# A change to a kernel

A Trainium2 kernel in Tile for eight cores. Each change is traced through the code before it is run; then its result is given, and at the end why.

## The inputs

From the reference program:

~~~python
D_MODEL = 1024
BATCH = 1
SEQ = 1024
DEPTH = 1
D_MIX = D_MODEL
D_HGRN = D_MIX // 2
D_CONV = D_MIX - D_HGRN
HGRN_HEAD_DIM = 128
HGRN_HEADS = D_HGRN // HGRN_HEAD_DIM
CHUNK = 64
CONV_WIDTH = 31
CONV_PAD = CONV_WIDTH // 2
N_IN = 5 * D_HGRN + 2 * D_CONV
PEER_HEADS = 8
PEER_KEYS = 128
PEER_EXPERTS = PEER_KEYS * PEER_KEYS
PEER_TOPK = 16
PEER_DKEY = 256
PEER_HALF = PEER_DKEY // 2
PEER_BLOCK = 128
EPS = 1e-6
kernel_name = 'hgrn2_conformer_peer_hybrid_encoder'
_drawn_inputs = setup_float32
def setup_float32(seed: int = 0) -> dict:
    key = jax.random.key(0)
    ks = jax.random.split(key, 24)
    nrm = jax.random.normal
    f32 = jnp.float32
    Dm = D_MODEL
    return {
        'x': nrm(ks[0], (BATCH, SEQ, Dm), f32),
        'c': nrm(ks[1], (BATCH, Dm), f32),
        'ada_w': nrm(ks[2], (DEPTH, Dm, 6 * Dm), f32) * (0.5 * Dm ** -0.5),
        'ada_b': nrm(ks[3], (DEPTH, 6 * Dm), f32) * 0.02,
        'norm_mix_g': 1.0 + 0.05 * nrm(ks[4], (DEPTH, Dm), f32),
        'w_in': nrm(ks[5], (DEPTH, Dm, N_IN), f32) * Dm ** -0.5,
        'lb_gamma_fwd': 0.1 * nrm(ks[6], (DEPTH + 1, D_HGRN), f32),
        'lb_gamma_bwd': 0.1 * nrm(ks[7], (DEPTH + 1, D_HGRN), f32),
        'hgrn_norm_g': 1.0 + 0.05 * nrm(ks[8], (DEPTH, D_HGRN), f32),
        'conv_w': nrm(ks[9], (DEPTH, CONV_WIDTH, D_CONV), f32) * CONV_WIDTH ** -0.5,
        'conv_b': 0.02 * nrm(ks[10], (DEPTH, D_CONV), f32),
        'conv_ln_g': 1.0 + 0.05 * nrm(ks[11], (DEPTH, D_CONV), f32),
        'conv_ln_b': 0.02 * nrm(ks[12], (DEPTH, D_CONV), f32),
        'w_out': nrm(ks[13], (DEPTH, D_MIX, Dm), f32) * D_MIX ** -0.5,
        'norm_ffn_g': 1.0 + 0.05 * nrm(ks[14], (DEPTH, Dm), f32),
        'peer_wq': nrm(ks[15], (DEPTH, Dm, PEER_HEADS * PEER_DKEY), f32) * Dm ** -0.5,
        'peer_keys1': nrm(ks[16], (DEPTH, PEER_KEYS, PEER_HALF), f32) * PEER_HALF ** -0.5,
        'peer_keys2': nrm(ks[17], (DEPTH, PEER_KEYS, PEER_HALF), f32) * PEER_HALF ** -0.5,
        'peer_u': nrm(ks[18], (DEPTH, PEER_EXPERTS, Dm), f32) * Dm ** -0.5,
        'peer_v': nrm(ks[19], (DEPTH, PEER_EXPERTS, Dm), f32),
        'final_ada_w': nrm(ks[20], (Dm, 2 * Dm), f32) * (0.5 * Dm ** -0.5),
        'final_ada_b': 0.02 * nrm(ks[21], (2 * Dm,), f32),
        'final_norm_g': 1.0 + 0.05 * nrm(ks[22], (Dm,), f32),
    }
def setup_float32(seed=0):
    import zlib
    import numpy as np
    out = dict(_drawn_inputs(seed))
    spreads = {}
    factors = {'norm_mix_g': 2.798,
     'lb_gamma_fwd': 8.0,
     'lb_gamma_bwd': 8.0,
     'hgrn_norm_g': 3.813,
     'conv_b': 16.163,
     'conv_ln_g': 11.946,
     'conv_ln_b': 29.683,
     'norm_ffn_g': 3.073}
    for name, (base, spread) in spreads.items():
        noise = np.random.default_rng([zlib.crc32(name.encode()), seed]).standard_normal(out[name].shape)
        drawn = base * np.exp(spread * noise) if base else spread * noise
        out[name] = __import__('jax').numpy.asarray(drawn.astype(out[name].dtype))
    for name, factor in factors.items():
        out[name] = (out[name] * factor).astype(out[name].dtype)
    return out
def setup_inputs():
    return {k: jnp.asarray(v).astype(jnp.bfloat16) for k, v in setup_float32(0).items()}
~~~

## The kernel

This version passes the check below. Parts that the changes do not touch are left out, as marked.

~~~python
import numpy as np
import ml_dtypes
import concourse.bass as bass
import concourse.tile as tile
from concourse import mybir
from concourse.kernels.custom_comms.mesh import tile_mesh_einops_device
F32 = mybir.dt.float32
BF = mybir.dt.bfloat16
I32 = mybir.dt.int32
ALU = mybir.AluOpType
ACT = mybir.ActivationFunctionType
AX = mybir.AxisListType
# ... lines 13 to 15 left out
EPS = 1e-6
# ... lines 17 to 27 left out
def kernel(tc, ins, outs):
# ... lines 29 to 73 left out
    with es:
# ... lines 75 to 79 left out
        def pt(name):
            return psT.tile([128, 1024], BF, tag="t", name=name)
        def pf2(name):
            return psA.tile([128, 2048], BF, tag="f", name=name, bufs=1)
# ... lines 84 to 91 left out
        nc.vector.memset(epsb[:], EPS)
# ... lines 93 to 105 left out
        fp = front.enter_context(tc.sbuf_pool(name="front", bufs=1))
        fp2 = front.enter_context(tc.sbuf_pool(name="front2", bufs=2))
        def rsqrt(dst, src):
            n, w = src.shape
            nc.gpsimd.tensor_scalar(dst, src, EPS, None, ALU.add)
            nc.gpsimd.tensor_tensor(dst, dst, mhalf[0:n, 0:w], ALU.pow)
        def rsqrt_dve(dst, src):
            n, w = src.shape
            v, y, u = [fp.tile([128, 8], F32, name="nt", tag=f"nt{j}")[0:n, 0:w] for j in range(3)]
            nc.vector.tensor_scalar(v, src, EPS, None, ALU.add)
            nc.vector.tensor_scalar(u.bitcast(I32), v.bitcast(I32), 1, None, ALU.logical_shift_right)
            nc.vector.tensor_scalar(y.bitcast(I32), u.bitcast(I32), -1.0, float(0x5f3759df), ALU.mult, ALU.add)
            for it in range(3):
                nc.vector.tensor_mul(u, y, y)
                nc.vector.tensor_mul(u, u, v)
                nc.vector.tensor_scalar(u, u, -0.5, 1.5, ALU.mult, ALU.add)
                nc.vector.tensor_mul(dst if it == 2 else y, y, u)
        def rsqrt_act(dst, src):
            n = src.shape[0]
            nc.scalar.activation(dst, src, ACT.Ln, bias=epsb[0:n])
            nc.scalar.activation(dst, dst, ACT.Exp, scale=-0.5)
# ... lines 127 to 143 left out
        fadaw = fp.tile([128, 8, 256], BF, name="fadaw", tag="h3")
# ... lines 145 to 151 left out
        for i in range(8):
            if i >= 4:
                late.append(i)
                continue
# ... lines 156 to 180 left out
        tp = pf2("tpv")
# ... lines 182 to 197 left out
        tp = pf2("tpa")
# ... lines 199 to 211 left out
        def square(i):
            acc = ssx[i // 2][:, i % 2:i % 2 + 1]
            if i in (2, 3):
                nc.vector.tensor_tensor_reduce(junk2[:], xs[:, i, :], xs[:, i, :], 1.0 / D, 0.0, ALU.mult, ALU.add, acc)
            else:
                nc.scalar.activation(junk[:], xs[:, i, :], ACT.Square, scale=1.0 / 32, accum_out=acc)
# ... lines 218 to 220 left out
        def xtr(i):
            tp = pt("tpx")
# ... lines 223 to 231 left out
        def build_dg(m, a, b):
            W, n = slice(a, b), b - a
            nc.gpsimd.affine_select(out=dgs[m // 2][:, m % 2, W, :],
                                    in_=cwv[:, m, W].unsqueeze(2).broadcast_to([128, n, 128]),
# ... lines 236 to 254 left out
        nc.vector.tensor_copy(keys[0:1, :, 0:1], ssx[0][0:1, 0:1].unsqueeze(1).broadcast_to([1, 2, 1]))
# ... lines 256 to 262 left out
        tp = pf2("tpc")
# ... lines 264 to 266 left out
        tpv = pt("tpv")
# ... lines 268 to 279 left out
        A1 = fp.tile([128, 8], F32, name="A1")
        nc.vector.scalar_tensor_tensor(A1[:], modC[:, 8:16], 1.0, col[:, 0:8], ALU.add, ALU.mult)
        wgc = persist.tile([128, 8, 1536], BF, name="wgc", tag="wgc")
        nc.vector.tensor_copy(wgc[0:1, 0, 0:1], A1[0:1, 0:1])
# ... lines 284 to 286 left out
        nc.vector.tensor_copy(cmask[0:1, 0:1], A1[0:1, 0:1])
        nc.sync.dma_start(out=cmask[:], in_=cm_d[:, :])
        un0 = persist.tile([128, 4, 1024], BF, name="un0", tag="ws")
        nc.vector.tensor_copy(un0[0:1, 0, 0:1], A1[0:1, 0:1])
        nc.sync.dma_start(out=un0[:], in_=ins["peer_u"][0][0:512, :].rearrange("(c p) d -> p c d", p=128))
        B1 = modC[:, 0:8]
        B1b = fp.tile([128, 8], BF, name="B1b")
        nc.vector.tensor_copy(B1b[:], B1)
        for j in range(2, 4):
            if j == 3:
                build_dg(0, 0, 10)
            rsqrt(rsx[j][:], ssx[j][:])
        xevac(0, tps[0], nc.vector.tensor_copy)
        xevac(1, tps[1], nc.vector.tensor_copy)
        tps = [xtr(2), xtr(3)]
        xscale(4)
        lbd = fp.tile([128, 4], F32, name="lbd")
        lb = fp.tile([128, 1], F32, name="lb")
        omlb = fp.tile([128, 1], F32, name="omlb")
        nomlb = fp.tile([128, 1], F32, name="nomlb")
        nc.vector.tensor_sub(lbd[:, 0:1], col[:, 8:9], col[:, 9:10])
        nc.vector.tensor_sub(lbd[:, 1:2], col[:, 10:11], col[:, 11:12])
        nc.vector.tensor_sub(lbd[:, 2:3], lbd[:, 1:2], lbd[:, 0:1])
        nc.vector.scalar_tensor_tensor(lbd[:, 3:4], lbd[:, 2:3], flags[:, 0:1], lbd[:, 0:1], ALU.mult, ALU.add)
        nc.scalar.activation(lb[:], lbd[:, 3:4], ACT.Sigmoid)
        nc.scalar.activation(omlb[:], lbd[:, 3:4], ACT.Sigmoid, scale=-1.0)
        xevac(2, tps[0], nc.scalar.copy)
        xevac(3, tps[1], nc.scalar.copy)
        warm(3, smask[:])
        tps = [xtr(4), xtr(5)]
        xscale(6)
        wz = fp.tile([128, 8, 128], BF, name="wz", tag="bba")
        wqs = fp.tile([128, 8, 128], BF, name="wqs", tag="bbb")
        for k in range(8):
            nc.vector.tensor_scalar(wz[:, k, :], wh[:, 1, k, :], A1[:, k:k + 1], None, ALU.mult)
        xevac(4, tps[0], nc.scalar.copy)
        xevac(5, tps[1], nc.vector.tensor_copy)
        pzs = {}
        def zproj(hf):
# ... lines 326 to 333 stand in the diff
        nc.vector.tensor_scalar(nomlb[:], omlb[:], -1.0, None, ALU.mult)
        wv = fp.tile([128, 8, 128], BF, name="wv", tag="c1")
        bz = fp.tile([128, 4], F32, name="bz")
        ps = pa("pb1")
        for j in range(2):
            for k in range(8):
                nc.tensor.matmul(ps[:, j:j + 1], lhsT=wh[:, j, k, :], rhs=B1b[:, k:k + 1], start=(k == 0), stop=(k == 7))
        nc.vector.tensor_copy(bz[:, 0:2], ps[:, 0:2])
        nc.vector.tensor_scalar(bz[:, 2:4], ps[:, 0:2], 0.5, None, ALU.mult)
        sso = fp.tile([128, 4], F32, name="sso")
        nc.gpsimd.memset(sso[:], 1.0)
        hoT = fp.tile([128, 8, 160], BF, name="hoT")
        ab = fp.tile([128, 2, 8, 2], F32, name="ab")
        for j, v in enumerate((A1[:], B1)):
            for e in range(2):
                nc.gpsimd.tensor_scalar(ab[:, j, :, e], v, flags[:, 1 + e:2 + e], None, ALU.mult)
        for k in range(8):
            nc.gpsimd.tensor_scalar(wv[:, k, :], wh[:, 2, k, :], A1[:, k:k + 1], None, ALU.mult)
        HS = [slice(0, 512), slice(512, 1024)]
        g1bc = fp.tile([128, 1024], BF, name="g1bc")
        g1d = fp.tile([128, 8, 128], BF, name="g1d", tag="abc")
        g1p = []
        def spread(hf):
            ps = pa("pbc")
            for kk in range(4):
                nc.tensor.matmul(ps[:, kk * 128:(kk + 1) * 128], lhsT=ones[:], rhs=g1d[:, hf * 4 + kk, :], start=True, stop=True)
            g1p.append(ps)
        def sso_squares():
            nc.scalar.activation(junk[:], xo[:], ACT.Square, scale=1.0 / 32, accum_out=sso[:, 0:1])
            nc.scalar.activation(junk[0:32, :], xh[:], ACT.Square, scale=1.0 / 32, accum_out=sso[0:32, 1:2])
            rsqrt(sso[:, 2:4], sso[:, 0:2])
        sg = fp.tile([128, 1024], F32, name="sg", tag="h1")
        qz = fp.tile([128, 1024], F32, name="qz", tag="h3")
        kf = fp.tile([128, 1024], BF, name="kf", tag="r5")
        logf = fp.tile([128, 1024], F32, name="logf", tag="h2")
        for hf in range(2):
            if hf == 1:
                sso_squares()
                zproj(1)
            nc.scalar.activation(sg[:, HS[hf]], pzs[hf][:], ACT.Sigmoid, bias=bz[:, 1:2])
            nc.vector.tensor_scalar(kf[:, HS[hf]], sg[:, HS[hf]], nomlb[:], omlb[:], ALU.mult, ALU.add)
            if hf == 0:
                nc.vector.tensor_tensor(g1d[:], ident[:].unsqueeze(1).broadcast_to([128, 8, 128]),
                                        modC[:, 16:24].unsqueeze(2).broadcast_to([128, 8, 128]), ALU.mult)
                for k in range(8):
                    nc.vector.tensor_scalar(wqs[:, k, :], wh[:, 0, k, :], A1[:, k:k + 1], None, ALU.mult)
        nc.scalar.preload_act_table_set("natural_log_exp_and_others")
        for hf in range(2):
            nc.scalar.activation(logf[:, HS[hf]], sg[:, HS[hf]], ACT.Ln, scale=omlb[:], bias=lb[:])
        for b in range(2):
            spread(b)
            nc.scalar.copy(g1bc[:, HS[b]], g1p[b][:])
        bvt = fp.tile([128, 128], BF, name="bvt")
        ps = pa("pb2")
        for k in range(8):
            nc.tensor.matmul(ps[:, 0:128], lhsT=B1b[:, k:k + 1].broadcast_to([128, 128]), rhs=wh[:, 2, k, :],
# ... lines 390 to 393 left out
        xnh = fp.tile([32, 1024], BF, name="xnh", tag="r2")
# ... lines 395 to 408 left out
        def scan_b(hf):
            nc.vector.tensor_tensor_scan(bb[:, HS[hf]], smask[:], logf[:, HS[hf]], 0.0, ALU.mult, ALU.add)
# ... lines 411 to 416 left out
        def queries_act(hf, ps):
            nc.scalar.activation(qz[:, HS[hf]], ps[:], ACT.Tanh, scale=0.5, bias=bz[:, 2:3])
            nc.scalar.activation(qh[:, HS[hf]], ps[:], ACT.Identity, scale=0.5, bias=bz[:, 2:3])
        def queries_mul(hf):
            nc.vector.scalar_tensor_tensor(qf[:, HS[hf]], qz[:, HS[hf]], 1.0, qh[:, HS[hf]], ALU.add, ALU.mult)
# ... lines 422 to 438 left out
        def mk_bl(hf, eng):
            eng.tensor_tensor(bl[:, N8[hf], :], b3[:, N8[hf], 63:64].broadcast_to([128, 8, 64]), b3[:, N8[hf], :], ALU.subtract)
        def mk_bm(hf, eng):
            eng.tensor_tensor(bm[:, N8[hf], :], b3[:, N8[hf], :], b3[:, N8[hf], 31:32].broadcast_to([128, 8, 64]), ALU.subtract)
        def exp_state(hf):
            nc.scalar.activation(e4[:, HS[hf]], blf[:, HS[hf]], ACT.Exp)
            nc.scalar.activation(an[hf][:], b3[:, N8[hf], 63], ACT.Exp)
        def exp_1(hf):
            nc.scalar.activation(e1[:, HS[hf]], bmf[:, HS[hf]], ACT.Exp)
        def exp_2(hf):
            nc.scalar.activation(e2[:, HS[hf]], bmf[:, HS[hf]], ACT.Exp, scale=-1.0)
        def exp_3(hf):
            nc.scalar.activation(e3[:, HS[hf]], bb[:, HS[hf]], ACT.Exp)
        def mk_ku(hf):
            nc.vector.tensor_mul(ku[:, HS[hf]], kf[:, HS[hf]], e4[:, HS[hf]])
        def tr_ku(hf):
            tp = pt("tku")
# ... lines 456 to 462 left out
        def mk_abc(hf):
            nc.gpsimd.tensor_copy(abc[:, :, 1:8], an[hf][:, 1:8].unsqueeze(1).broadcast_to([128, 128, 7]))
# ... lines 465 to 472 left out
        def scan_s(hf, pu):
            if hf == 1:
                nc.vector.scalar_tensor_tensor(pu[:, :, 0], Sb0[:].rearrange("p (d n) -> p d n", n=8)[:, :, 7], an[1][:, 0:1],
                                               pu[:, :, 0], ALU.mult, ALU.add)
            nc.vector.tensor_tensor_scan((Sb0, Sb1)[hf][:], abc[:].rearrange("p d n -> p (d n)"),
                                         pu[:].rearrange("p d n -> p (d n)"), 0.0, ALU.mult, ALU.add)
        def mk_rel(hf):
            H, N = HS[hf], N8[hf]
            nc.vector.tensor_mul(qr[:, H], qf[:, H], e1[:, H])
# ... lines 482 to 484 left out
        def mk_qe(hf):
            nc.vector.tensor_mul(qe[:, HS[hf]], qf[:, HS[hf]], e3[:, HS[hf]])
# ... lines 487 to 495 left out
        def scores_mask(hf, ps):
            nc.vector.copy_predicated(sT[:, hf * 4:(hf + 1) * 4, :], cmask[:].unsqueeze(1).broadcast_to([128, 4, 128]), ps[:].rearrange("p (i t) -> p i t", i=4))
        def outputs(hf, eng):
            ps = pa("po")
            for i in range(4):
                t = hf * 4 + i
                nc.tensor.matmul(ps[:, i * 128:(i + 1) * 128], lhsT=vv[:, t, :], rhs=sT[:, t, :], start=True, stop=False)
                for j in range(0 if t else 1, 2):
                    n = 2 * t + j
                    nc.tensor.matmul(ps[:, i * 128 + j * 64:i * 128 + (j + 1) * 64], lhsT=SbS[(n - 1) // 8][:, :, (n - 1) % 8],
# ... lines 506 to 513 left out
        cyb = fp.tile([128, 4, 128], BF, name="cyb")
        def gate_mm(ps, ms):
            for m in ms:
                for k in range(8):
                    nc.tensor.matmul(ps[:, m * 128:(m + 1) * 128], lhsT=wg[:, k, m * 128:(m + 1) * 128],
                                     rhs=hoT[:, k, 16:144], start=(k == 0), stop=(k == 7))
        def gate_act(ps):
            nc.scalar.activation(gs[:], ps[:].rearrange("p (m t) -> p m t", m=4), ACT.Tanh, scale=0.5)
        def gate_mul(ps):
            nc.vector.scalar_tensor_tensor(sgate[:], gs[:], 1.0, ps[:].rearrange("p (m t) -> p m t", m=4), ALU.add, ALU.mult)
        def conv_in_mm(m):
            pz = pa("pca")
            for k in range(8):
                nc.tensor.matmul(pz[:, 160:320], lhsT=wc[:, k, 512 + m * 128:512 + (m + 1) * 128],
                                 rhs=hoT[:, k, :], start=(k == 0), stop=(k == 7))
            for k in range(8):
                nc.tensor.matmul(pz[:, 0:160], lhsT=wc[:, k, m * 128:(m + 1) * 128],
                                 rhs=hoT[:, k, :], start=(k == 0), stop=(k == 7))
            return pz
        def conv_in_mul(m, pz):
            csg = fp2.tile([128, 160], F32, name="csg")
            nc.scalar.activation(csg[:], pz[:, 160:320], ACT.Tanh, scale=0.5)
            nc.vector.scalar_tensor_tensor(hc[m][:], csg[:], 1.0, pz[:, 0:160], ALU.add, ALU.mult)
        def conv(m):
            pc = pa("pcv")
            for w in range(31):
                nc.tensor.matmul(pc[:, 0:128], lhsT=dgs[m // 2][:, m % 2, w, :], rhs=hc[m][:, w + 1:w + 129],
                                 start=(w == 0), stop=(w == 30))
            nc.scalar.activation(cyb[:, m, :], pc[:, 0:128], ACT.Identity, bias=col2[:, 20 + m:21 + m])
            nc.scalar.activation(cy[:, m, :], pc[:, 0:128], ACT.Identity, bias=col2[:, 20 + m:21 + m])
        pv0 = values(0)
        scan_b(0)
        mk_bl(0, nc.vector)
        scan_b(1)
        exp_state(0)
# ... lines 549 to 558 stand in the diff
        tp0 = tr_ku(0)
# ... lines 560 to 579 stand in the diff
        nc.gpsimd.memset(abc[:, :, 0], 0.0)
        nc.gpsimd.memset(zz[:, 0, :, 32:64], 0.0)
        nc.gpsimd.memset(zz[:, 1, :, 0:32], 0.0)
        nc.gpsimd.memset(zz[:, 2, :, 0:32], 0.0)
        mk_abc(0)
        mk_bl(1, nc.gpsimd)
        mk_bm(1, nc.gpsimd)
# ... lines 587 to 593 stand in the diff
        mk_rel(0)
        mk_qe(0)
        mk_abc(1)
        pv1 = values(1)
        exp_1(1)
        exp_2(1)
        exp_3(1)
        queries_mul(1)
        mk_rel(1)
        vcopy(1, pv1)
        tp1 = tr_ku(1)
        cp_ku(1, tp1)
        ps0 = scores_mm(0)
        scores_mask(0, ps0)
        pz0 = conv_in_mm(0)
        pu1 = updates(1)
        ps1 = scores_mm(1)
        mk_qe(1)
        scores_mask(1, ps1)
        scan_s(1, pu1)
        conv_in_mul(0, pz0)
        osend = fp.tile([128, 8, 128], BF, name="osend", tag="r5")
        outputs(0, nc.scalar.copy)
        pz1 = conv_in_mm(1)
        conv_in_mul(1, pz1)
        pg = pa("pg")
        gate_mm(pg, range(4))
        gate_act(pg)
        outputs(1, nc.vector.tensor_copy)
        pz2 = conv_in_mm(2)
        build_dg(2, 0, 16)
        build_dg(2, 16, 31)
        build_dg(3, 0, 16)
        wo = persist.tile([128, 8, 1024], BF, name="wo", tag="w16", bufs=3)
        for a in range(2):
            nc.sync.dma_start(out=wo[:, a * 4:(a + 1) * 4, :], in_=w_out[a * 512:(a + 1) * 512, :].rearrange("(k p) c -> p k c", p=128))
        orecv = fp.tile([128, 8, 128], BF, name="orecv", tag="r2")
# ... lines 631 to 633 left out
        def u_transpose(c, act):
            un = un0[:, c, :] if c < 4 else un1[:, c - 4, :]
            tp = pt("tu")
            for k in range(8):
                nc.tensor.transpose(tp[:, k * 128:(k + 1) * 128], un[:, k * 128:(k + 1) * 128], ident[:])
            eng = nc.scalar.copy if act else nc.vector.tensor_copy
            eng(uT[:, c, :, :], tp[:].rearrange("p (k t) -> p k t", k=8))
        col2 = fp.tile([128, 32], F32, name="col2")
        tp = pt("tpc")
        nc.tensor.transpose(tp[:, 0:32], vec2[:], ident[0:32, 0:32])
        conv_in_mul(2, pz2)
        gate_mul(pg)
        nc.vector.tensor_copy(col2[:], tp[:, 0:32])
        for k in (4, 5):
            nc.vector.tensor_mul(wo[:, k, :], wo[:, k, :], g1bc[:])
        fng = persist.tile([128, 8], F32, name="fng")
        nc.vector.tensor_copy(fng[:], col2[:, 8:16])
        hng = fp.tile([128, 4], F32, name="hng")
        nc.vector.tensor_scalar(hng[:], col2[:, 16:20], 0.5, None, ALU.mult)
        hgb = fp.tile([128, 8], F32, name="hgb")
        nc.vector.tensor_scalar(hgb[:], col2[:, 24:32], 0.5, None, ALU.mult)
        A2 = fp.tile([128, 8], F32, name="A2")
        nc.vector.scalar_tensor_tensor(A2[:], modC[:, 32:40], 1.0, col2[:, 0:8], ALU.add, ALU.mult)
        pz3 = conv_in_mm(3)
        conv_in_mul(3, pz3)
        conv(0)
        for k in range(4):
            nc.gpsimd.tensor_tensor(wo[:, k, :], wo[:, k, :], g1bc[:], ALU.mult)
        of = fp.tile([128, 4, 128], F32, name="of", tag="h1")
        osq = fp.tile([128, 4, 128], BF, name="osq", tag="r1")
        oT = fp.tile([128, 8, 128], BF, name="oT", tag="e1")
        ol = fp.tile([128, 512], F32, name="ol", tag="h2")
        for m in range(4):
            nc.vector.tensor_add(of[:, m, :], orecv[:, m, :], orecv[:, 4 + m, ::-1])
        wqt = [persist.tile([128, 8, 1024], BF, name=f"wq{j}", tag="w16", bufs=3) for j in range(2)]
        un1 = persist.tile([128, 12, 1024], BF, name="un1", tag="wgc")
        def load_wq(j):
            nc.vector.tensor_copy(wqt[j][0:1, 0, 0:1], of[0:1, 0, 0:1])
            nc.sync.dma_start(out=wqt[j][:], in_=wq[:, j * 1024:(j + 1) * 1024].rearrange("(k p) c -> p k c", p=128))
# ... lines 673 to 680 stand in the diff
        nc.tensor.matmul(pon[:], lhsT=ones[:], rhs=osq[:].rearrange("p m t -> p (m t)"), start=True, stop=True)
        nc.scalar.preload_act_table_set("natural_log_exp_and_others")
        rsqrt_act(ol[:], pon[:])
        for m in range(4):
            nc.vector.scalar_tensor_tensor(of[:, m, :], of[:, m, :], hng[:, m:m + 1], sgate[:, m, :], ALU.mult, ALU.mult)
        for k in (6, 7):
            nc.vector.tensor_mul(wo[:, k, :], wo[:, k, :], g1bc[:])
        conv(2)
        nc.vector.tensor_mul(oT[:, 0:4, :], of[:], ol[:].rearrange("p (m t) -> p m t", m=4))
        for j in range(2):
            tp = pt("tpk")
            nc.tensor.transpose(tp[:, 0:128], keys[:, j, :], ident[:])
            nc.vector.tensor_copy(keysT[:, j, :], tp[:, 0:128])
        conv(3)
        load_wq(1)
        load_un1(1)
        pm = pa("pmu")
        for m in range(4):
            nc.tensor.matmul(pm[:, 0:128], lhsT=ones[:], rhs=cyb[:, m, :], start=(m == 0), stop=(m == 3))
        pmix = [pa("pmix0"), pa("pmix1")]
        for hf in range(2):
            nc.tensor.matmul(pmix[hf][:], lhsT=ident[:], rhs=xo[:, HS[hf]], start=True, stop=False)
        cd = fp.tile([128, 4, 128], F32, name="cd", tag="r3")
        nc.vector.scalar_tensor_tensor(cd[:], pm[:, 0:128].unsqueeze(1).broadcast_to([128, 4, 128]), -1.0 / 512, cy[:],
                                       ALU.mult, ALU.add)
        csq = fp.tile([128, 4, 128], BF, name="csq", tag="r5")
        nc.scalar.activation(csq[:], cd[:], ACT.Square, scale=512.0 ** -0.5)
        u_transpose(0, 0)
        pv2 = pa("pvar")
        for m in range(4):
            nc.tensor.matmul(pv2[:, 0:128], lhsT=ones[:], rhs=csq[:, m, :], start=(m == 0), stop=(m == 3))
        crs = fp.tile([128, 128], F32, name="crs")
        rsqrt_act(crs[:], pv2[:, 0:128])
        nc.scalar.preload_act_table_set("exp_and_others")
        for hf in range(2):
            for k in range(4):
                nc.tensor.matmul(pmix[hf][:], lhsT=oT[:, k, :], rhs=wo[:, k, HS[hf]], start=False, stop=False)
        nc.vector.tensor_tensor(cd[:], cd[:], crs[:].unsqueeze(1).broadcast_to([128, 4, 128]), ALU.mult)
        cs = fp.tile([128, 4, 128], F32, name="cs", tag="e2")
        for m in range(4):
            nc.scalar.activation(cs[:, m, :], cd[:, m, :], ACT.Tanh, scale=hgb[:, m:m + 1], bias=hgb[:, 4 + m:5 + m])
        cl = fp.tile([128, 4, 128], F32, name="cl", tag="c1")
        for m in range(4):
            nc.vector.tensor_scalar(cl[:, m, :], cd[:, m, :], hgb[:, m:m + 1], hgb[:, 4 + m:5 + m], ALU.mult, ALU.add)
        for a in range(2):
            M = slice(2 * a, 2 * a + 2)
# ... lines 727 to 742 stand in the diff
        th2 = [pt("th2a"), pt("th2b")]
        for k in range(8):
            nc.tensor.transpose(th2[k // 4][:, k % 4 * 128:(k % 4 + 1) * 128], hnb[k // 4][:, k % 4 * 128:(k % 4 + 1) * 128], ident[:])
        for k in range(4):
            nc.vector.tensor_scalar(hn2T[0][:, k, :], th2[0][:, k * 128:(k + 1) * 128], A2[:, k:k + 1], modC[:, 24 + k:25 + k], ALU.mult, ALU.add)
            nc.scalar.activation(hn2T[1][:, k, :], th2[1][:, k * 128:(k + 1) * 128], ACT.Identity, scale=A2[:, 4 + k:5 + k],
                                 bias=modC[:, 28 + k:29 + k])
# ... lines 750 to 756 stand in the diff
        for hf in range(2):
            tile_mesh_einops_device(tc, hall[:, hf], hn2T[hf][:], repeat="R p k t -> S p R k t", replica_groups=RG)
        qa = tc.manual_schedule(engines={PE, SCA})
        qa.__enter__()
        skey = persist.tile([128, 16, 128], F32, name="skey", tag="ws")
        def queries(m4):
            ps = pa("pqy")
            for j in range(4):
                m = m4 * 4 + j
                for k in range(8):
                    nc.tensor.matmul(ps[:, j * 128:(j + 1) * 128], lhsT=wqt[m // 8][:, k, (m % 8) * 128:(m % 8 + 1) * 128],
                                     rhs=hn2T[k // 4][:, k % 4, :], start=(k == 0), stop=(k == 7))
            qTb = fp2.tile([128, 512], BF, name="qTb")
            nc.scalar.copy(qTb[:], ps[:])
            return qTb
        def key_scores(m4, qTb):
            ps2 = pa("psy")
            for j in range(4):
                m = m4 * 4 + j
                nc.tensor.matmul(ps2[:, j * 128:(j + 1) * 128], lhsT=qTb[:, j * 128:(j + 1) * 128],
                                 rhs=keysT[:, m % 2, :], start=True, stop=True)
            nc.vector.scalar_tensor_tensor(
                skey[:, m4 * 4:(m4 + 1) * 4, :].bitcast(I32), ps2[:].rearrange("p (j n) -> p j n", j=4).bitcast(I32),
                -128, iotai[:].unsqueeze(1).broadcast_to([128, 4, 128]), ALU.bitwise_and, ALU.bitwise_or)
        qTb = queries(0)
        for m4 in range(1, 4):
            qn = queries(m4)
            key_scores(m4 - 1, qTb)
            qTb = qn
        key_scores(3, qTb)
        vts = []
        nc.gpsimd.tensor_copy(sel[0:1, 0, 0:1], hall[0:1, 1, 0, 0, 0:1])
        nc.sync.dma_start(out=sel[:], in_=sel_d[:, :, :])
        for a in range(2):
# ... lines 791 to 807 left out
        r2 = rng[:].rearrange("p (h s) -> p h s", s=2)
        rs = pp.tile([128, 8], F32, name="rs")
        nc.vector.tensor_add(rs[:], r2[:, :, 0], r2[:, :, 1])
# ... lines 811 to 816 left out
        nc.vector.tensor_tensor(dif[:], tops[:], tops[:, :, 15:16].broadcast_to([128, 16, 16]), ALU.subtract)
        qi = pp.tile([128, 16, 16], I32, name="qi")
        nc.vector.tensor_tensor(dif[:].rearrange("p (h s) j -> p h (s j)", s=2),
                                dif[:].rearrange("p (h s) j -> p h (s j)", s=2),
                                ri[:].unsqueeze(2).broadcast_to([128, 8, 32]), ALU.mult)
        nc.vector.tensor_scalar(qi[:], dif[:], BASEQ / 2, None, ALU.add)
# ... lines 823 to 828 left out
        for h in range(8):
            cand = pp2.tile([128, 16, 16], I32, name="cand", tag="oa")
            nc.gpsimd.tensor_tensor(cand[:], pk[:, 2 * h, :].unsqueeze(2).broadcast_to([128, 16, 16]),
                                    pk[:, 2 * h + 1, :].unsqueeze(1).broadcast_to([128, 16, 16]), ALU.add)
# ... lines 833 to 845 left out
        nc.vector.tensor_tensor(sc[:], slq[:], slq[:, :, 0:1].broadcast_to([128, 8, 16]), ALU.subtract)
        nc.vector.tensor_tensor(sc[:], sc[:], rs[:].unsqueeze(2).broadcast_to([128, 8, 16]), ALU.mult)
        slT = pp.tile([128, 3, 128], BF, name="slT")
        ex = pp.tile([128, 8, 16], F32, name="ex")
        def routing_end():
# ... lines 851 to 855 left out
            nc.vector.tensor_tensor(slots[:, 2, :, :], ex[:], zr[:].unsqueeze(2).broadcast_to([128, 8, 16]), ALU.mult)
            nc.vector.tensor_copy(slots[:, 0, :, :], sl1[:])
            nc.vector.tensor_copy(slots[:, 1, :, :], sl2[:])
            tp = pt("tsl")
# ... lines 860 to 867 left out
        def w_build(step):
# ... lines 869 to 873 left out
            def bc16(j):
                return slT[:, j, tt0:tt0 + 16].unsqueeze(1).broadcast_to([128, 128, 16])
# ... lines 876 to 892 left out
        def spread_all(dst, src):
            dg = pp2.tile([128, 8, 128], BF, name="dg8", tag="oa")
            nc.vector.tensor_tensor(dg[:], ident[:].unsqueeze(1).broadcast_to([128, 8, 128]),
                                    src.unsqueeze(2).broadcast_to([128, 8, 128]), ALU.mult)
# ... lines 897 to 902 left out
        nc.vector.scalar_tensor_tensor(gfc[:], modC[:, 56:64], 1.0, fng[:], ALU.add, ALU.mult)
        for hf in range(2):
            for c in range(16):
                if hf == 0 and c < 6:
                    u_transpose(c + 10, 1)
                ps = pa("pact")
                for k in range(8):
                    nc.tensor.matmul(ps[:], lhsT=uT[:, c, k, :],
                                     rhs=hall[:, k // 4, hf * 4:(hf + 1) * 4, k % 4, :], start=(k == 0), stop=(k == 7))
                nc.scalar.activation(Ag[:, c, :, hf * 4:(hf + 1) * 4, :],
                                     ps[:].rearrange("p (R q t) -> p q R t", R=4, q=8), ACT.Gelu)
                if hf == 0 and c == 10:
                    nc.scalar.activation(ex[:], sc[:], ACT.Exp)
                if hf == 0 and c == 12:
                    routing_end()
                if hf == 0 and c in (13, 14, 15):
                    spread_all(*((g2bc, modC[:, 40:48]), (gfbc, gfc[:]), (fshbc, modC[:, 48:56]))[c - 13])
                step = 16 * hf + c - 15
                if 0 <= step < 16 and step % 2 == 0:
                    w_build(step // 2)
        qa.__exit__(None, None, None)
        groups = [(0, 4), (4, 7), (7, 8)]
        ss3 = pp.tile([128, 4], F32, name="ss3")
        ym = tc.manual_schedule(engines={PE, SCA})
        ym.__enter__()
        outv = out[0].rearrange("(r p) d -> p r d", p=128)
        pfins = {}
        def group_start(g):
            rows = slice(groups[g][0] * 16, groups[g][1] * 16)
            np_ = rows.stop - rows.start
            if g % 2:
                pfin = [psT.tile([128, 512], F32, tag="t", name=f"pfin{j}") for j in range(2)]
            else:
                pfb = psA.tile([128, 2, 512], F32, tag="f", name="pfin", bufs=1)
                pfin = [pfb[:, 0, :], pfb[:, 1, :]]
            pfins[g] = pfin
# ... lines 939 to 945 stand in the diff
            for c0, c1 in ((0, 8), (8, 14), (14, 16)) if q == 0 else ((0, 16),):
# ... lines 947 to 952 stand in the diff
                                     rhs=vts[c // 8][:, c % 8, HS[hf]], start=(c == 0), stop=(c == 15))
                nc.vector.tensor_mul(ysend[:, HS[hf]], ps[:], g2bc[:, HS[hf]])
            yrecv = pp2.tile([128, 1024], BF, name="yrecv", tag="ob")
            tile_mesh_einops_device(tc, yrecv[:], ysend[:], rearrange="R (S a) d -> S (R a) d", replica_groups=RG)
            return yrecv
        def reduce(q, yrecv):
            if q == 7:
                return reduce_last(yrecv)
            g = [i for i, (a, b) in enumerate(groups) if a <= q < b][0]
            rows = slice(groups[g][0] * 16, groups[g][1] * 16)
            np_ = rows.stop - rows.start
            if q == groups[g][0]:
                group_start(g)
            pfin = pfins[g]
            for hf in range(2):
                nc.tensor.matmul(pfin[hf][0:np_, :], lhsT=sel[:, q, rows], rhs=yrecv[:, HS[hf]],
                                 start=False, stop=(q == groups[g][1] - 1))
            if q < groups[g][1] - 1:
                return
            zj = pp.tile([128, 1024], BF, name="zj", tag="irep")
            zo = pp2.tile([128, 1024], BF, name="zo")
            for hf in range(2):
                nc.scalar.activation(zj[0:np_, HS[hf]], pfin[hf][0:np_, :], ACT.Square, scale=1.0 / 32, accum_out=ss3[0:np_, hf:hf + 1])
            nc.vector.tensor_add(ss3[0:np_, 2:3], ss3[0:np_, 0:1], ss3[0:np_, 1:2])
            if g == 0:
                nc.scalar.preload_act_table_set("natural_log_exp_and_others")
            rsqrt_act(ss3[0:np_, 3:4], ss3[0:np_, 2:3])
            for hf in range(2):
                z1 = pp2.tile([128, 512], F32, name="z1", tag="tz")
                nc.vector.scalar_tensor_tensor(z1[0:np_, :], pfin[hf][0:np_, :], ss3[0:np_, 3:4], gfbc[0:np_, HS[hf]], ALU.mult, ALU.mult)
                nc.vector.tensor_add(zo[0:np_, HS[hf]], z1[0:np_, :], fshbc[0:np_, HS[hf]])
            oall = persist.tile([128, 8, 1024], BF, name="oall", tag="w16", bufs=3)
            tile_mesh_einops_device(tc, oall[0:np_], zo[0:np_, :], repeat="R p d -> S p R d", replica_groups=RG)
            nc.sync.dma_start(out=outv[rows, :, :], in_=oall[0:np_])
# ... lines 987 to 991 left out
        def last_gains():
            g8 = pp.tile([128, 2, 8], BF, name="g8")
            nc.vector.tensor_copy(g8[:, 0, :], gfc[:])
            nc.vector.tensor_copy(g8[:, 1, :], modC[:, 48:56])
            g8T = pp.tile([8, 2, 128], BF, name="g8T")
            for j in range(2):
                tp = pt("tg8")
                nc.tensor.transpose(tp[0:8, 0:128], g8[:, j, :], ident[:])
                nc.vector.tensor_copy(g8T[:, j, :], tp[0:8, 0:128])
            ps = pa("pgf")
            for j in range(2):
                nc.tensor.matmul(ps[:, j * 128:(j + 1) * 128], lhsT=finc[0:8, 17, :], rhs=g8T[:, j, :], start=True, stop=True)
            nc.vector.tensor_copy(gfs[:], ps[:, 0:256].rearrange("p (j c) -> p j c", j=2))
        def last_start():
            pfl = psA.tile([128, 2, 512], F32, tag="f", name="pfl", bufs=1)
            for n, h in enumerate((h2h, h2l)):
                for j in range(8):
                    nc.tensor.matmul(pfl[:, 0, 0:128], lhsT=finc[:, 8 + j, :], rhs=h[:, j * 128:(j + 1) * 128],
                                     start=(n == 0 and j == 0), stop=False)
            pfins[2] = pfl
        def reduce_last(yrecv):
            pfl = pfins[2]
            fin_ps = pfl[:, 0, 0:128]
            for j in range(8):
                nc.tensor.matmul(fin_ps, lhsT=finc[:, j, :], rhs=yrecv[:, j * 128:(j + 1) * 128], start=False, stop=(j == 7))
            zj = pp.tile([128, 128], BF, name="zj", tag="irep")
            ssl = pp.tile([128, 2], F32, name="ssl")
            nc.scalar.activation(zj[:], fin_ps, ACT.Square, scale=1.0 / 32, accum_out=ssl[:, 0:1])
            nc.tensor.matmul(pfl[:, 1, 0:1], lhsT=G2[:], rhs=ssl[:, 0:1], start=True, stop=True)
            rsqrt_act(ssl[:, 1:2], pfl[:, 1, 0:1])
            zl = pp2.tile([128, 128], F32, name="zl", tag="tmp")
            zo = pp2.tile([128, 128], BF, name="zo", tag="zo")
            nc.vector.scalar_tensor_tensor(zl[:], fin_ps, ssl[:, 1:2], gfs[:, 0, :], ALU.mult, ALU.mult)
            nc.vector.tensor_add(zo[:], zl[:], gfs[:, 1, :])
            oall = persist.tile([128, 8, 128], BF, name="oall", tag="w16", bufs=3)
            tile_mesh_einops_device(tc, oall[:], zo[:], repeat="R p d -> S p R d", replica_groups=RG)
            nc.sync.dma_start(out=out[0].rearrange("(r t) d -> r (t d)", r=8)[:, 112 * D:].rearrange("r (p c) -> p r c", p=128),
# ... lines 1029 to 1040 stand in the diff
~~~

## The check

Each version is built for the chip and then run in the instruction-level simulator with its race detector on. The run must end, and the outputs must be finite and agree with the reference within bounds. A version can fail by a data race, a semaphore race, a deadlock, NaN or inf, wrong values, a read of memory that it has not written, or a refusal by the build. The simulator fills memory that was never written with NaN and refuses most reads of bytes that still belong to an earlier tile. Tile gives a tile its slot at its first write; tiles of one tag take their slots in the order in which the code first writes them, while other ready work may be reordered; a deadlock over slots is found when the kernel is built.

## Change 1, to the kernel above

~~~diff
--- before.py
+++ after.py
@@ -326,8 +326,8 @@
             ps = pzs[hf] = pa("pz")
             for k in range(8):
                 nc.tensor.matmul(ps[:], lhsT=wz[:, k, :], rhs=xT[:, hf * 4:hf * 4 + 4, k, :], start=(k == 0), stop=(k == 7))
+        zproj(0)
         tp6 = xtr(6)
-        zproj(0)
         tp7 = xtr(7)
         xevac(6, tp6, nc.vector.tensor_copy)
         xevac(7, tp7, nc.scalar.copy)
@@ -549,10 +549,11 @@
         mk_ku(0)
         mk_bm(0, nc.vector)
         vcopy(0, pv0)
+        nc.scalar.preload_act_table_set("exp_and_others")
         tpo = pt("tpo")
         for k in range(8):
             nc.tensor.transpose(tpo[:, k * 128:(k + 1) * 128], xnm[:, k * 128:(k + 1) * 128], ident[:])
-        tph = pt("tph")
+        tph = pf2("tph")
         for k in range(8):
             nc.tensor.transpose(tph[:, k * 32:(k + 1) * 32], xnh[:, k * 128:(k + 1) * 128], ident[0:32, 0:32])
         pq0 = queries_mm(0)
@@ -560,20 +561,20 @@
         pq1 = queries_mm(1)
         cp_ku(0, tp0)
         exp_1(0)
-        nc.scalar.preload_act_table_set("exp_and_others")
         queries_act(0, pq0)
+        exp_state(1)
         exp_2(0)
         exp_3(0)
         Sb0 = fp.tile([128, 1024], BF, name="Sb0", tag="r3")
         Sb1 = fp.tile([128, 1024], BF, name="Sb1", tag="h3")
         SbS = [s_[:].rearrange("p (d n) -> p d n", n=8) for s_ in (Sb0, Sb1)]
-        for k in range(8):
-            nc.vector.tensor_scalar(hoT[:, k, 16:144], tpo[:, k * 128:(k + 1) * 128], A1[:, k:k + 1], B1[:, k:k + 1], ALU.mult, ALU.add)
         hal = fp.tile([128, 8, 32], F32, name="hal")
         hal4 = hal[:].rearrange("p k (a b) -> p k a b", b=16)
         abb = [ab[:, j].unsqueeze(3).broadcast_to([128, 8, 2, 16]) for j in range(2)]
         nc.vector.tensor_tensor(hal4, tph[:, 0:256].rearrange("p (k a b) -> p k a b", k=8, b=16), abb[0], ALU.mult)
         nc.vector.tensor_tensor(hoT[:].rearrange("p k (a b) -> p k a b", b=16)[:, :, 0::9, :], hal4, abb[1], ALU.add)
+        for k in range(8):
+            nc.vector.tensor_scalar(hoT[:, k, 16:144], tpo[:, k * 128:(k + 1) * 128], A1[:, k:k + 1], B1[:, k:k + 1], ALU.mult, ALU.add)
         qf = fp.tile([128, 1024], BF, name="qf", tag="r2")
         queries_mul(0)
         build_dg(0, 10, 31)
@@ -587,7 +588,6 @@
         build_dg(1, 0, 16)
         build_dg(1, 16, 31)
         pu0 = updates(0)
-        exp_state(1)
         queries_act(1, pq1)
         scan_s(0, pu0)
         mk_ku(1)
@@ -673,8 +673,9 @@
         def load_un1(b):
             nc.sync.dma_start(out=un1[:, 6 * b:6 * b + 6, :],
                               in_=ins["peer_u"][0][512 + 768 * b:1280 + 768 * b, :].rearrange("(c p) d -> p c d", p=128))
+        nc.vector.tensor_copy(un1[0:1, 0, 0:1], of[0:1, 0, 0:1])
+        load_un1(0)
         load_wq(0)
-        load_un1(0)
         nc.scalar.activation(osq[:], of[:], ACT.Square, scale=128.0 ** -0.5)
         conv(1)
         pon = pa("pon")
@@ -727,16 +728,21 @@
             nc.vector.scalar_tensor_tensor(oT[:, 4 + 2 * a:6 + 2 * a, :], cs[:, M, :], 1.0, cl[:, M, :], ALU.add, ALU.mult)
         nc.scalar.preload_act_table_set("natural_log_exp_and_others")
         for c in (1, 2):
-            u_transpose(c, c % 2)
+            u_transpose(c, 0)
         ss2 = fp.tile([128, 4], F32, name="ss2")
         junk = fp.tile([128, 1024], BF, name="junk", tag="r2")
         for hf in range(2):
-            for k in range(4, 8):
+            for k in (4, 5):
+                nc.tensor.matmul(pmix[hf][:], lhsT=oT[:, k, :], rhs=wo[:, k, HS[hf]], start=False, stop=False)
+        for hf in range(2):
+            for k in (6, 7):
                 nc.tensor.matmul(pmix[hf][:], lhsT=oT[:, k, :], rhs=wo[:, k, HS[hf]], start=False, stop=(k == 7))
             nc.scalar.activation(junk[:, HS[hf]], pmix[hf][:], ACT.Square, scale=1.0 / 32, accum_out=ss2[:, hf:hf + 1])
-        u_transpose(3, 0)
-        nc.vector.tensor_add(ss2[:, 2:3], ss2[:, 0:1], ss2[:, 1:2])
-        rsqrt_act(ss2[:, 3:4], ss2[:, 2:3])
+        nc.vector.tensor_scalar(ss2[:, 2:3], ss2[:, 0:1], EPS, None, ALU.add)
+        for c in (3, 4):
+            u_transpose(c, 0)
+        nc.scalar.activation(ss2[:, 3:4], ss2[:, 1:2], ACT.Ln, bias=ss2[:, 2:3])
+        nc.scalar.activation(ss2[:, 3:4], ss2[:, 3:4], ACT.Exp, scale=-0.5)
         hnb = [fp.tile([128, 512], BF, name=f"hnb{j}", tag=f"e{3 + j}") for j in range(2)]
         nc.vector.tensor_scalar(hnb[0][:], pmix[0][:], ss2[:, 3:4], None, ALU.mult)
         nc.scalar.activation(hnb[1][:], pmix[1][:], ACT.Copy, scale=ss2[:, 3:4])
@@ -750,7 +756,7 @@
         for hf in range(2):
             nc.vector.tensor_copy(h2h[:, HS[hf]], pmix[hf][:])
             nc.vector.tensor_sub(h2l[:, HS[hf]], pmix[hf][:], h2h[:, HS[hf]])
-        for c in range(4, 10):
+        for c in range(5, 10):
             u_transpose(c, 1)
         f0.__exit__(None, None, None)
         hall = persist.tile([128, 2, 8, 4, 128], BF, name="hall", tag="w16", bufs=3)
@@ -939,7 +945,7 @@
             for hf in range(2):
                 nc.tensor.matmul(pfin[hf][0:np_, :], lhsT=ident[:, rows], rhs=h2h[:, HS[hf]], start=True, stop=False)
                 nc.tensor.matmul(pfin[hf][0:np_, :], lhsT=ident[:, rows], rhs=h2l[:, HS[hf]], start=False, stop=False)
-        def expert_sum(q):
+        def expert_sum(q, between=None):
             wr = wrs[q // 2]
             t0 = (q % 2) * 16
             wv = wr.rearrange("p R c t -> p c R t")[:, :, :, t0:t0 + 16]
@@ -947,6 +953,8 @@
                 nc.vector.tensor_tensor(Ag[:, c0:c1, q, :, :], Ag[:, c0:c1, q, :, :], wv[:, c0:c1], ALU.mult)
             ysend = pp2.tile([128, 1024], BF, name="ysend", tag="oa")
             for hf in range(2):
+                if hf == 1 and between is not None:
+                    between()
                 ps = pa("py")
                 for c in range(16):
                     nc.tensor.matmul(ps[:], lhsT=Ag[:, c, q, :, :].rearrange("p R t -> p (R t)"),
@@ -1029,12 +1037,13 @@
                               in_=oall[:])
         yr = expert_sum(0)
         for q in range(1, 8):
+            if q == 7:
+                yr = expert_sum(q, lambda: (reduce(6, yr), last_start()))
+                continue
             yn = expert_sum(q)
             reduce(q - 1, yr)
             yr = yn
             if q == 1:
                 last_gains()
-            if q == 7:
-                last_start()
         reduce(7, yr)
         ym.__exit__(None, None, None)
~~~

### Trace

1. The diff, in order.
- Hunk 1: `zproj(0)` moves ahead of `xtr(6)`. It touches one `pa("pz")` bank and a `psT` tile.
- Hunk 2: the `exp_and_others` preload moves up, and `tph` goes from `pt` (tag "t", one bank) to `pf2` (tag "f", `bufs=1`, two banks).
- Hunk 3: the preload leaves its old place, `exp_state(1)` is inserted after `queries_act(0, pq0)`, and the two writers of `hoT` swap order.
- Hunk 4: the old `exp_state(1)` after `pu0 = updates(0)` goes away.
- Hunk 5: a one-element write to `un1` and `load_un1(0)` come ahead of `load_wq(0)`.
- Hunk 6: copy engines of `u_transpose`, a split of the `pmix` loop, and a new form of the `ss2` reciprocal root.
- Hunk 7: the loop over `u_transpose` starts at 5.
- Hunks 8 to 10: `expert_sum` gets `between`, and `reduce(6)` with `last_start` runs inside `expert_sum(7)`.

2. Hunk 1. `zproj(0)` reads `xT[:, 0:4, k, :]` and `wz`. `wz` is filled by the eight `tensor_scalar` lines before it, and `xevac(0)` to `xevac(3)` stand above. `xtr(6)` yields a tile of another tag, read only by `xevac(6, tp6, ...)` below. No input of either call is made by the other, so the swap closes.

3. Hunk 2, `tph`. The transposes write `tph[:, k * 32:(k + 1) * 32]`, k = 0..7, so columns 0 to 255 bf16, the first 512 bytes of the first bank. The reader takes `tph[:, 0:256]`, exactly these. Does the single "f" slot free itself? The earlier `tpv`, `tpa` and `tpc` come before it in the code; their readers lie in left-out lines. The last printed read of `tph` is the `hal4` multiply, before `pu0 = updates(0)`. Should `pu0` use tag "f" (its lines are left out), it waits for a VectorE read whose own inputs, `tph` and `ab`, do not depend on `updates`. No cycle is seen here.

4. Hunk 3, the `hoT` swap. `hoT` viewed as ten blocks of 16 with `0::9` names blocks 0 and 9, that is columns 0:16 and 144:160. The other loop writes 16:144. The two are disjoint, and `tpo` simply lives a little longer, until the next readers on the same engine. This closes.

5. Hunk 3, `exp_state(1)`. With hf = 1 it issues
`nc.scalar.activation(e4[:, HS[hf]], blf[:, HS[hf]], ACT.Exp)` over columns 512:1024, and
`nc.scalar.activation(an[hf][:], b3[:, N8[hf], 63], ACT.Exp)`.
The question is who has written each source by this point.

6. The second source is `bb` through `b3`. `scan_b(1)` writes `bb[:, HS[1]]` and is called right before `exp_state(0)`, so `b3[:, N8[1], 63]` is ready.

7. The first source is `bl`, of which `blf` is by its use the flat view (its creation is in left-out lines). The printed writer is `mk_bl`: `eng.tensor_tensor(bl[:, N8[hf], :], ...)`. For hf = 0 the call `mk_bl(0, nc.vector)` stands before `exp_state(0)`. `N8[0]` covers eight chunks of 64, so 512 columns, the half that `exp_state(0)` reads. For hf = 1 the only printed call is `mk_bl(1, nc.gpsimd)`, after `mk_abc(0)`.

8. The line numbers show whether another call may hide between. The old lines 549 to 558 are the ten lines of hunk 2 from `mk_ku(0)` to `pq0 = queries_mm(0)`; `tp0 = tr_ku(0)` is 559; hunk 3 covers 560 to 579 in full; `nc.gpsimd.memset(abc[:, :, 0], 0.0)` is 580 and `mk_bl(1, nc.gpsimd)` is 585. Thus every top-level line from `pv0 = values(0)` to 585 is printed. Among them `mk_bm(0)` writes `bm`, not `bl`, and `mk_ku(0)` writes `ku`.

9. After the change the code order is `queries_act(0, pq0)`, `exp_state(1)`, ..., `mk_abc(0)`, `mk_bl(1, nc.gpsimd)`. In the old code `exp_state(1)` came after `pu0 = updates(0)`, past line 585, where the write preceded it. Could the scheduler put the write first anyway? Dependencies are taken from the order in which the code accesses the tile: a read traced before a write makes the write wait for the read. The later `mk_bl(1)` is therefore ordered behind the activation, never ahead of it. There is no race; the read is firmly ordered before its producer.

10. What bytes are read? `bl` has its slot from `mk_bl(0)`, but only its first half is written. The second half, 512 elements per partition, holds what the slot held before: bytes of an earlier tile if the tag is shared, else the NaN fill. The tile's tag is in left-out lines. Either case is a read of bytes that this tile has not written. In the NaN case, `e4[:, 512:1024]` would carry NaN into `mk_ku(1)`, `tr_ku(1)` and `updates(1)`, but the offending read comes before any of that.

11. Hunk 5. `un1` is first written by `un1[0:1, 0, 0:1]` from `of[0:1, 0, 0:1]`, which the `tensor_add` loop wrote. It takes the "wgc" slot after the earlier tile's readers; `conv_in_mm(3)` is above. The DMA then overwrites chunk 0 to 5, ordered behind the small write. This closes.

12. Hunks 6 and 7. `ss2[:, 2:3]` becomes s0 + EPS and is the bias of `Ln` over s1, so Ln(s0 + s1 + EPS), then Exp of minus half: the same value. A [128,1] bias pointer is legal on ScalarE by the Trainium skill's ScalarE activation page. k = 4, 5 run for both halves, then 6, 7 with `stop=(k == 7)`; each half sums all of k = 0..7. The `u_transpose` indices are 0; 1, 2; 3, 4; 5 to 9; then 10 to 15: each c once. For c = 4 it reads `un1[:, 0]`, loaded by `load_un1(0)`.

13. Hunks 8 to 10. For q = 1..6 the loop is as before. At q = 7, `yr` in the lambda is still the result of `expert_sum(6)` as the assignment happens only on return. `reduce(6)` is the end of group 1 (4, 7) and uses the "t" pair; `last_start` takes "f", whose group 0 tile was finished by `reduce(3)`. `reduce(7, yr)` then finds `pfins[2]` set. No fault is found here.

14. Weighing: step 9 is certain on every schedule, as Tile itself orders the write behind the read, and it comes in the front part before all else that changed. The activation in `exp_state(1)` should be stopped on the unwritten half of `bl`. The forecast is a read of memory not written by this tile.

Verdict before the run: it reads memory that it has not written, or goes out of bounds (chance of passing: 3 in 100).

### Result

The version read memory that it had not written, or went out of bounds.

~~~text
concourse.bass_interp.WorkerFailure: Worker process crashed during simulation: 1 (exit code 1), 2 (exit code 1), 3 (exit code 1), 4 (exit code 1), 5 (exit code 1), 6 (exit code 1), 7 (exit code 1), 8 (exit code 1)
Worker 1 raised RuntimeError: Attempt to read data for sbuf tensor bl_587 (id: 92) accessed memory that's potentially conflicting with
- sg_520 (line 365, id: 79)
(The other workers' errors are in this exception's `raised`, and on stderr.)
~~~

## Trying a fix

Steps 9 and 10 found it: the moved `exp_state(1)` reads the second half of `bl_587` before `mk_bl(1, nc.gpsimd)` writes it, and those bytes still belong to `sg_520`. The write must come first; `scan_b(1)` already supplies its input, so the activation can stay early.

~~~diff
--- before.py
+++ after.py
@@ -549,4 +549,5 @@
         mk_ku(0)
         mk_bm(0, nc.vector)
+        mk_bl(1, nc.gpsimd)
         vcopy(0, pv0)
         nc.scalar.preload_act_table_set("exp_and_others")
@@ -584,5 +585,4 @@
         nc.gpsimd.memset(zz[:, 2, :, 0:32], 0.0)
         mk_abc(0)
-        mk_bl(1, nc.gpsimd)
         mk_bm(1, nc.gpsimd)
         build_dg(1, 0, 16)
~~~

The subtraction now follows `scan_b(1)` and precedes `exp_state(1)`, so the activation waits for the 512 columns it reads. No tile, slot or byte is added, and the halves of `bl` are disjoint. The earlier GpSimd work has no printed input made by a later line. What remains is a second fault hidden so far, most likely in the reordered exchanges around `expert_sum(7)` or in the single "f" slot, whose other users are partly left out. Chance of passing: 80 in 100.

The patched version passed the check.

The run confirms that the earlier write of the second half cures the fault in the simulator; the patched version was not run on a chip. The order that was missing is added, and all the change's edits stay. `mk_bl(1, nc.gpsimd)` now stands ahead of `build_dg(0, 10, 31)`; just before `exp_state(1)` was another place. The pass is of all hunks together, so none is proven alone.

## Why change 1 failed

Tile takes dependencies from the order in which the code makes its accesses. A write that stands after a read of the same bytes waits for that read, so it cannot serve as its producer. That the second half of `bl` was unwritten at the read follows from the order of the code, and the message agrees.

Before the change `exp_state(1)` stood after `pu0 = updates(0)`, below the write, and that order alone protected it. A chip would be harmed too (not run): `e4` would get the exponential of stale bytes, and `mk_ku(1)` multiplies it into `ku`.

The trace in hindsight. The forecast was right. Steps 7 to 9 decided it, and they hold.

One clause of step 14 is false: the read does not come "before all else that changed", since the edits of hunks 1 and 2 stand before it in the code. The forecast does not rest on that clause.

Step 10 left open whether the slot held an earlier tile or the NaN fill, because the line that makes `bl` is left out; the message settles it for the earlier tile. Step 3 could not see the lines of `updates`. Its finding that no cycle is seen for `tph` in tag "f", and the closures of steps 11 to 13, agree with the patched version, which keeps those edits and passed.

To carry over. When a call that reads a tile, or a part of one, is moved earlier, find the calls that write those same bytes and check that they still come first in the code. Tile orders a later write behind the read and does not supply the missing producer.
